# A change to a kernel

A Trainium2 kernel in Tile for eight cores. Each change is traced through the code before it is run; then its result is given, and at the end why.

## The inputs

From the reference program:

~~~python
D_MODEL = 1024
BATCH = 1
SEQ = 1024
DEPTH = 1
SSM_EXPAND = 2
SSM_D_INNER = SSM_EXPAND * D_MODEL
SSM_HEAD_DIM = 64
SSM_HEADS = SSM_D_INNER // SSM_HEAD_DIM
SSM_GROUPS = 8
SSM_STATE = 128
SSM_CONV = 4
SSM_CHUNK = 256
SSM_XBC = SSM_D_INNER + 2 * SSM_GROUPS * SSM_STATE
SC_WIDTH = D_MODEL
SC_CONV = 3
D_IN_PROJ = SSM_D_INNER + SSM_XBC + SSM_HEADS + 4 * SC_WIDTH
SPLIT_Z = SSM_D_INNER
SPLIT_XBC = SPLIT_Z + SSM_XBC
SPLIT_DT = SPLIT_XBC + SSM_HEADS
SPLIT_SCB = SPLIT_DT + SC_WIDTH
SPLIT_SCC = SPLIT_SCB + SC_WIDTH
SPLIT_SCX = SPLIT_SCC + SC_WIDTH
N_BRANCH = 2
DN_ALPHA = (2 * DEPTH) ** 0.25
DN_BETA = (8 * DEPTH) ** -0.25
LN_EPS = 1e-5
RMS_EPS = 1e-5
DT_MIN = 1e-3
DT_MAX = 1e-1
kernel_name = "hybrid_ssd_shortconv_gated_merge"
_drawn_inputs = setup_float32
def setup_float32(seed: int = 0) -> dict:
    key = jax.random.key(0)
    ks = jax.random.split(key, 20)
    f32 = jnp.float32
    nrm = lambda k, shape, sc: jax.random.normal(k, shape, f32) * sc
    u_dt = jax.random.uniform(ks[7], (DEPTH, SSM_HEADS), f32)
    dt0 = jnp.exp(u_dt * (math.log(DT_MAX) - math.log(DT_MIN)) + math.log(DT_MIN))
    dt_bias = dt0 + jnp.log(-jnp.expm1(-dt0))
    return {
        "x": nrm(ks[0], (BATCH, SEQ, D_MODEL), 1.0),
        "c": nrm(ks[1], (BATCH, D_MODEL), 1.0),
        "w_mod": nrm(ks[2], (DEPTH, D_MODEL, 3 * D_MODEL), 0.5 * D_MODEL ** -0.5),
        "b_mod": nrm(ks[3], (DEPTH, 3 * D_MODEL), 0.01),
        "w_in": nrm(ks[4], (DEPTH, D_MODEL, D_IN_PROJ), D_MODEL ** -0.5),
        "conv_ssm_w": nrm(ks[5], (DEPTH, SSM_CONV, SSM_XBC), SSM_CONV ** -0.5),
        "conv_ssm_b": nrm(ks[6], (DEPTH, SSM_XBC), 0.01),
        "dt_bias": dt_bias,
        "a_log": jnp.log(jax.random.uniform(ks[8], (DEPTH, SSM_HEADS), f32, 1.0, 16.0)),
        "d_skip": 1.0 + nrm(ks[9], (DEPTH, SSM_HEADS), 0.1),
        "ssm_norm_w": 1.0 + nrm(ks[10], (DEPTH, SSM_D_INNER), 0.1),
        "conv_sc_w": nrm(ks[11], (DEPTH, SC_CONV, SC_WIDTH), SC_CONV ** -0.5),
        "w_branch_a": nrm(ks[12], (DEPTH, SSM_D_INNER, D_MODEL), DN_BETA * SSM_D_INNER ** -0.5),
        "w_branch_b": nrm(ks[13], (DEPTH, SC_WIDTH, D_MODEL), DN_BETA * SC_WIDTH ** -0.5),
        "w_gate": nrm(ks[14], (DEPTH, D_MODEL, N_BRANCH * D_MODEL), D_MODEL ** -0.5),
        "b_gate": nrm(ks[15], (DEPTH, N_BRANCH * D_MODEL), 0.01),
        "w_out": nrm(ks[16], (DEPTH, D_MODEL, D_MODEL), DN_BETA * D_MODEL ** -0.5),
        "ln_g": 1.0 + nrm(ks[17], (DEPTH, D_MODEL), 0.1),
        "ln_b": nrm(ks[18], (DEPTH, D_MODEL), 0.01),
    }
def setup_float32(seed=0):
    import zlib
    import numpy as np
    out = dict(_drawn_inputs(seed))
    spreads = {}
    factors = {'b_mod': 8.0,
     'conv_ssm_b': 8.0,
     'd_skip': 8.0,
     'ssm_norm_w': 6.386,
     'b_gate': 30.065,
     'ln_b': 5.848}
    for name, (base, spread) in spreads.items():
        noise = np.random.default_rng([zlib.crc32(name.encode()), seed]).standard_normal(out[name].shape)
        drawn = base * np.exp(spread * noise) if base else spread * noise
        out[name] = __import__('jax').numpy.asarray(drawn.astype(out[name].dtype))
    for name, factor in factors.items():
        out[name] = (out[name] * factor).astype(out[name].dtype)
    return out
def setup_inputs():
    return {k: jnp.asarray(v).astype(jnp.bfloat16) for k, v in setup_float32(0).items()}
~~~

## The kernel

This version passes the check below.

~~~python
from concourse import mybir
import concourse.bass as bass
from concourse.libnrt import logical_to_physical_core_id, PhysicalAddress, get_fabric
A = mybir.AluOpType
AF = mybir.ActivationFunctionType
BF = mybir.dt.bfloat16
F32 = mybir.dt.float32
I32 = mybir.dt.int32
AX = mybir.AxisListType
SP = mybir.EngineType.SP
POOL = mybir.EngineType.Pool
ALPHA = 2.0 ** 0.25
ALLC = ("core_a", "core_b", "hbm")
def input_shard_spec():
    return {
        "c": (None, ALLC),
        "w_mod": (None, ALLC, None),
        "dt_bias": (None, ALLC),
        "a_log": (None, ALLC),
        "d_skip": (None, ALLC),
        "ssm_norm_w": (None, ALLC),
        "conv_sc_w": (None, None, ALLC),
    }
def core_address(logical, node):
    return PhysicalAddress.from_phys(
        logical_to_physical_core_id(logical, node, trn_type="TRN2"), node_id=node)
def route_mask(a, b):
    return get_fabric().get_dma_mask(a.rid, int(a.se_id), b.rid, int(b.se_id))
def kernel(tc, ins, outs):
    nc = tc.nc
    groups = [list(range(8))]
    V, S, P, T, SY = nc.vector, nc.scalar, nc.gpsimd, nc.tensor, nc.sync
    def after(a, b, sync=True):
        kind = mybir.DependencyClass.Sync if sync else mybir.DependencyClass.NoSync
        tc.add_manual_dep(a.ins, b.ins.name, mybir.DependencyInfo(kind, mybir.DependencyReason.DATA))
    with tc.sbuf_pool(name="keep", bufs=1) as kp, \
            tc.sbuf_pool(name="work", bufs=2) as wp, \
            tc.psum_pool(name="ps", bufs=1) as pp, \
            tc.manual_schedule(engines={SP}):
        def keep(name, shape, dt=BF):
            return kp.tile(shape, dt, name=name)
        def work(name, shape, dt=BF, bufs=2):
            return wp.tile(shape, dt, name=name, tag=name, bufs=bufs)
        def ps(tag, shape, dt=F32):
            return pp.tile(shape, dt, name="p_" + tag, tag=tag, bufs={"mm": 3, "tr": 2, "cs": 2, "y": 1}[tag])
        modall = keep("modall", [128, 8, 16], F32)
        gatall = keep("gatall", [128, 8, 8], F32)
        ub = keep("ub", [128, 2, 8, 512])
        uT = [ub[:, h] for h in range(2)]
        yrecv = [keep(f"yrecv{h}", [128, 8, 192]) for h in range(2)]
        wa_lo = keep("wa_lo", [128, 8, 1024])
        wa_hi = ub[:].rearrange("p h r f -> p (h r f)").rearrange("p (k n) -> p k n", k=8)
        wo = keep("wo", [128, 8, 1024])
        win = keep("win", [128, 10240])
        fin = [win[:, 4096 * h:4096 * h + 4096].rearrange("p (r f) -> p r f", r=8) for h in range(2)]
        shared = [modall[:], gatall[:]] + uT + [t[:] for t in yrecv]
        with tc.collective(replica_groups=groups, shared_outs=shared, sems=6) as cc:
            def broadcast(slot, out, src, **kw):
                inc = cc.remote_dma_broadcast_einops(out, src, remote_sem=cc.sems[slot], **kw)
                cc.wait_inc(cc.sems[slot], inc, acquire=[out])
            gather_all = dict(repeat="R p f -> S p R f")
            wmod = wo[:, 0:3, :].rearrange("p a b -> p (a b)")
            xo = keep("xo", [128, 1024])
            ccol = keep("ccol", [128, 1])
            S.dma_start(out=wmod[:, 0:1024], in_=ins["w_mod"][0, :, 0:1024])
            S.dma_start(out=ccol[:], in_=ins["c"].rearrange("o p -> p o"))
            S.dma_start(out=wmod[:, 1024:2048], in_=ins["w_mod"][0, :, 1024:2048])
            rows2 = keep("rows2", [45, 128])
            S.dma_start(out=rows2[0:24, :], in_=ins["b_mod"][0].rearrange("(k f) -> k f", f=128))
            S.dma_start(out=rows2[24:40, :], in_=ins["b_gate"][0].rearrange("(k f) -> k f", f=128))
            S.dma_start(out=rows2[40:43, :], in_=ins["conv_sc_w"][0])
            S.dma_start(out=rows2[43:45, :], in_=ins["ssm_norm_w"][0].rearrange("(k f) -> k f", f=128))
            pid = SY.partition_id()
            for h in range(2):
                SY.dma_start(out=xo[64 * h:64 * h + 64, :], in_=ins["x"][0, bass.ds(pid * 64 + 512 * h, 64), :])
            win_d = ins["w_in"][0].rearrange("(k p) n -> p k n", p=128)
            def load_win(off, base, n):
                t = win[:, off:off + 8 * n].rearrange("p (k n) -> p k n", k=8)
                return t, SY.dma_start(out=t, in_=win_d[:, :, bass.ds(pid * n + base, n)])
            w_xs, _ = load_win(0, 2048, 256)
            w_dt = keep("w_dt", [128, 8, 4])
            SY.dma_start(out=w_dt[:], in_=win_d[:, :, bass.ds(pid * 4 + 6144, 4)])
            rows = keep("rows", [20, 128])
            cw, cbi = ins["conv_ssm_w"][0], ins["conv_ssm_b"][0]
            for t in range(2):
                SY.dma_start(out=rows[4 * t:4 * t + 4, :], in_=cw[:, bass.ds(pid * 256 + 128 * t, 128)])
            SY.dma_start(out=rows[8:12, :], in_=cw[:, bass.ds(pid * 128 + 2048, 128)])
            SY.dma_start(out=rows[12:16, :], in_=cw[:, bass.ds(pid * 128 + 3072, 128)])
            SY.dma_start(out=rows[16:18, :], in_=cbi[bass.ds(pid * 256, 256)].rearrange("(k f) -> k f", f=128))
            SY.dma_start(out=rows[18:19, :], in_=cbi[bass.ds(pid * 128 + 2048, 128)].unsqueeze(0))
            SY.dma_start(out=rows[19:20, :], in_=cbi[bass.ds(pid * 128 + 3072, 128)].unsqueeze(0))
            hv = keep("hv", [128, 12])
            for q, nm in enumerate(("dt_bias", "a_log", "d_skip")):
                S.dma_start(out=hv[:, 4 * q:4 * q + 4], in_=ins[nm][0:1, :].broadcast_to([128, 4]))
            ident = keep("ident", [128, 128])
            triu = keep("triu", [128, 128])
            slow = keep("slow", [128, 128])
            ones = keep("ones", [128, 128])
            eps = keep("eps", [128, 1], F32)
            P.memset(ones[:], 1.0)
            def select(dst, src, op, step=1):
                P.affine_select(out=dst, in_=src, pattern=[[step, 128]], compare_op=op, fill=0.0,
                                base=0, channel_multiplier=-step)
            select(ident[:], ones[:], A.is_equal)
            V.memset(eps[:], 1e-5)
            def rsqrt(v, n, iters=2):
                sh = work("rs_sh", [128, 8], I32)
                y = work("rs_y", [128, 8], I32)
                hvv = work("rs_h", [128, 8], F32)
                t = work("rs_t", [128, 8], F32)
                V.tensor_scalar(sh[:, 0:n], v.bitcast(I32), 1, None, op0=A.logical_shift_right)
                V.tensor_scalar(y[:, 0:n], sh[:, 0:n], -1, 0x5F3759DF, op0=A.mult, op1=A.add)
                V.tensor_scalar(hvv[:, 0:n], v, -0.5, None, op0=A.mult)
                yf = y[:, 0:n].bitcast(F32)
                for _ in range(iters):
                    V.tensor_tensor(t[:, 0:n], yf, yf, op=A.mult)
                    V.tensor_tensor(t[:, 0:n], t[:, 0:n], hvv[:, 0:n], op=A.mult)
                    V.scalar_tensor_tensor(yf, t[:, 0:n], 1.5, yf, op0=A.add, op1=A.mult)
                return yf
            p_mod = ps("cs", [128, 24])
            modv = keep("modv", [128, 24], F32)
            for j in range(16):
                T.matmul(p_mod[:, j:j + 1], wmod[:, 128 * j:128 * j + 128], ccol[:], start=True, stop=True)
            modv_i = V.tensor_copy(modv[:, 0:16], p_mod[:, 0:16])
            broadcast(0, modall[:], modv[:, 0:16], **gather_all)
            st = keep("ln_st", [128, 12], F32)
            mv = keep("ln_mv", [128, 2], F32)
            r = keep("ln_r", [128, 1], F32)
            for q in range(2):
                V.bn_stats(st[:, 6 * q:6 * q + 6], xo[:, 512 * q:512 * q + 512])
            V.bn_aggr(mv[:], st[:])
            S.activation(r[:], mv[:, 1:2], AF.Ln, bias=eps[:])
            S.activation(r[:], r[:], AF.Exp, scale=-0.5)
            xn = keep("xn", [128, 1024])
            for q in range(2):
                V.tensor_scalar(xn[:, 512 * q:512 * q + 512], xo[:, 512 * q:512 * q + 512], mv[:, 0:1], r[:],
                                op0=A.subtract, op1=A.mult)
            pt = ps("tr", [128, 8, 128], BF)
            for k in range(8):
                T.transpose(pt[:, k, :], xn[:, 128 * k:128 * k + 128], ident[:])
            p_r2 = ps("tr", [128, 45], BF)
            T.transpose(p_r2[:], rows2[:], ident[0:45, 0:45])
            col2 = keep("col2", [128, 45], F32)
            V.tensor_copy(col2[:], p_r2[:])
            V.tensor_scalar(col2[:, 8:16], col2[:, 8:16], 1.0, None, op0=A.add)
            scw, nrm = col2[:, 40:43], col2[:, 43:45]
            bgb = keep("bgb", [128, 16])
            V.tensor_copy(bgb[:], col2[:, 24:40])
            ss_ = keep("ss_", [128, 16], F32)
            V.tensor_reduce(ss_[:], modall[:].rearrange("p r f -> p f r"), axis=AX.X, op=A.add)
            V.tensor_tensor(ss_[:], ss_[:], col2[:, 0:16], op=A.add)
            usend = keep("usend", [128, 2, 8, 64])
            last_u = None
            for h in range(2):
                for k in range(8):
                    src = pt[:, k, 64 * h:64 * h + 64]
                    if k % 3 != 2:
                        last_u = V.tensor_scalar(usend[:, h, k, :], src, ss_[:, 8 + k:9 + k], ss_[:, k:k + 1],
                                                 op0=A.mult, op1=A.add)
                    else:
                        S.activation(usend[:, h, k, :], src, AF.Identity, scale=ss_[:, 8 + k:9 + k],
                                     bias=ss_[:, k:k + 1])
                broadcast(1 + h, uT[h], usend[:, h].rearrange("p k t -> p (k t)"), **gather_all)
            uv = [u.rearrange("p r (k t) -> p r k t", t=64) for u in uT]
            w_B, ld = load_win(2048, 4096, 128)
            after(ld, modv_i)
            w_C, ld = load_win(3072, 5120, 128)
            after(ld, last_u)
            w_z, _ = load_win(4096, 0, 256)
            w_sc = [load_win(6144 + 1024 * q, 6176 + 1024 * q, 128)[0] for q in range(4)]
            wg = keep("wg", [128, 8, 2048])
            wgd = ins["w_gate"][0].rearrange("(k p) n -> p k n", p=128)
            SY.dma_start(out=wmod[:, 2048:3072], in_=ins["w_mod"][0, :, 2048:3072])
            for q in range(8):
                SY.dma_start(out=wg[:, :, 256 * q:256 * q + 256], in_=wgd[:, :, 256 * q:256 * q + 256])
            wb = keep("wb", [128, 8, 1024])
            wbd = ins["w_branch_b"][0].rearrange("(k p) n -> p k n", p=128)
            for q in range(4):
                SY.dma_start(out=wb[:, 2 * q:2 * q + 2, :], in_=wbd[:, 2 * q:2 * q + 2, :])
            wad = ins["w_branch_a"][0].rearrange("(k p) n -> p k n", p=128)
            for q in range(4):
                SY.dma_start(out=wa_lo[:, 2 * q:2 * q + 2, :], in_=wad[:, 2 * q:2 * q + 2, :])
            for j in range(16, 24):
                T.matmul(p_mod[:, j:j + 1], wmod[:, 128 * j:128 * j + 128], ccol[:], start=True, stop=True)
            V.tensor_copy(modv[:, 16:24], p_mod[:, 16:24])
            wod = ins["w_out"][0].rearrange("(k p) n -> p k n", p=128)
            for q in range(4):
                SY.dma_start(out=wo[:, 2 * q:2 * q + 2, :], in_=wod[:, 2 * q:2 * q + 2, :])
            lng = keep("lng", [128, 512])
            lnb = keep("lnb", [128, 512])
            for c in range(2):
                cs = slice(512 * c, 512 * c + 512)
                SY.dma_start(out=lng[64 * c:64 * c + 64, :], in_=ins["ln_g"][0:1, cs].broadcast_to([64, 512]))
                SY.dma_start(out=lnb[64 * c:64 * c + 64, :], in_=ins["ln_b"][0:1, cs].broadcast_to([64, 512]))
            select(triu[:], ones[:], A.is_ge)
            select(slow[:], ones[:], A.is_gt, -1)
            p_rows = ps("tr", [128, 20], BF)
            T.transpose(p_rows[:], rows[:], ident[0:20, 0:20])
            col = keep("col", [128, 20], F32)
            V.tensor_copy(col[:], p_rows[:])
            cxw = [[col[:, 4 * t + k:4 * t + k + 1] for k in range(4)] for t in range(4)]
            cxb = [col[:, 16 + t:17 + t] for t in range(4)]
            raw = [keep(f"raw{t}", [128, 515]) for t in range(4)]
            act = [keep(f"act{t}", [128, 1024]) for t in range(4)]
            cx = keep("cx", [128, 1026])
            for t in range(4):
                P.memset(raw[t][:, 0:3], 0.0)
            P.memset(cx[:, 0:2], 0.0)
            wx = [w_xs[:, :, 0:128], w_xs[:, :, 128:256], w_B, w_C]
            zg = keep("zg", [128, 8, 256])
            ysend = [keep(f"ysend{h}", [128, 8, 3, 64]) for h in range(2)]
            silu_gate = []
            def silu(out, in_):
                i = S.activation(out, in_, AF.Silu)
                for g in silu_gate:
                    after(i, g, sync=False)
                return i
            def b512(tag="b512", bufs=6):
                return work(tag, [128, 512], bufs=bufs)
            def proj(w, h):
                p = ps("mm", [128, 512])
                for k in range(8):
                    T.matmul(p[:], w[:, k, :], uv[h][:, :, k, :], start=k == 0, stop=k == 7)
                return p
            def conv_x(t, h):
                p = proj(wx[t], h)
                if h:
                    P.tensor_copy(raw[t][:, 0:3], raw[t][:, 512:515])
                S.activation(raw[t][:, 3:515], p[:], AF.Copy)
                acc = b512()
                S.activation(acc[:], p[:], AF.Identity, scale=cxw[t][3], bias=cxb[t])
                pr = b512("pr", 2)
                P.tensor_scalar(pr[:], raw[t][:, 0:512], cxw[t][0], None, op0=A.mult)
                for k in (2, 1):
                    nxt = b512()
                    V.scalar_tensor_tensor(nxt[:], raw[t][:, k:k + 512], cxw[t][k], acc[:],
                                           op0=A.mult, op1=A.add)
                    acc = nxt
                nxt = b512()
                V.tensor_tensor(nxt[:], acc[:], pr[:], op=A.add)
                return nxt
            def proj_z(h):
                for q in range(2):
                    p = ps("mm", [128, 2, 256])
                    for i in range(2):
                        tt = 4 * q + 2 * i
                        for k in range(8):
                            for c in range(2):
                                T.matmul(p[64 * c:64 * c + 64, i, :], uv[h][:, tt + c, k, :], w_z[:, k, :],
                                         start=k == 0, stop=k == 7)
                    j = 4 * h + 2 * q
                    silu(zg[:, j:j + 2, :], p[:])
            def proj_sc(h):
                o = 512 * h
                pc = proj(w_sc[1], h)
                scc = b512()
                S.activation(scc[:], pc[:], AF.Copy)
                px = proj(w_sc[2], h)
                V.tensor_tensor(cx[:, 2 + o:2 + o + 512], px[:], scc[:], op=A.mult)
                pg = proj(w_sc[3], h)
                g1 = b512()
                silu(g1[:], pg[:])
                acc = b512()
                V.tensor_scalar(acc[:], cx[:, o:o + 512], scw[:, 0:1], None, op0=A.mult)
                for k in range(1, 3):
                    nxt = b512()
                    V.scalar_tensor_tensor(nxt[:], cx[:, o + k:o + k + 512], scw[:, k:k + 1], acc[:],
                                           op0=A.mult, op1=A.add)
                    acc = nxt
                gv = b512()
                V.tensor_tensor(gv[:], g1[:], acc[:], op=A.mult)
                pb = proj(w_sc[0], h)
                V.tensor_tensor(ysend[h][:, :, 2, :], pb[:].rearrange("p (s t) -> p s t", t=64),
                                gv[:].rearrange("p (s t) -> p s t", t=64), op=A.mult)
            L = keep("L", [128, 8, 4, 128])
            def decays():
                p = ps("cs", [128, 8, 4])
                for j in range(8):
                    for k in range(8):
                        for c in range(2):
                            T.matmul(p[64 * c:64 * c + 64, j, :], uv[j // 4][:, 2 * (j % 4) + c, k, :], w_dt[:, k, :],
                                     start=k == 0, stop=k == 7)
                hvf = keep("hvf", [128, 12], F32)
                V.tensor_copy(hvf[:], hv[:])
                ea = keep("ea", [128, 4], F32)
                S.activation(ea[:], hvf[:, 4:8], AF.Exp)
                dtv = keep("dtv", [128, 8, 4], F32)
                bc = lambda ap: ap.unsqueeze(1).broadcast_to([128, 8, 4])
                V.tensor_tensor(dtv[:], p[:], bc(hvf[:, 0:4]), op=A.add)
                na = work("na", [128, 8, 4], F32)
                V.scalar_tensor_tensor(na[:], dtv[:], -1.0, dtv[:], op0=A.mult, op1=A.min)
                S.activation(na[:], na[:], AF.Exp)
                S.activation(na[:], na[:], AF.Ln, bias=1.0)
                V.scalar_tensor_tensor(dtv[:], dtv[:], 0.0, na[:], op0=A.max, op1=A.add)
                am = keep("am", [128, 8, 4])
                V.scalar_tensor_tensor(am[:], dtv[:], -1.0, bc(ea[:]), op0=A.mult, op1=A.mult)
                rhs = []
                for j in range(8):
                    rh = work("rh", [128, 4, 128])
                    (V if j < 5 else P).tensor_tensor(
                        rh[:], triu[:].unsqueeze(1).broadcast_to([128, 4, 128]),
                        am[:, j, :].unsqueeze(2).broadcast_to([128, 4, 128]), op=A.mult)
                    pseg = ps("cs", [128, 4, 128])
                    T.matmul(pseg[:], slow[:], rh[:], start=True, stop=True)
                    last = S.activation(L[:, j], pseg[:], AF.Exp)
                    if j == 0:
                        dth = keep("dth", [128, 8, 4])
                        V.tensor_copy(dth[:], dtv[:])
                        dsk = keep("dsk", [128, 4])
                        V.tensor_copy(dsk[:], hvf[:, 8:12])
                        p2 = ps("tr", [128, 3, 8, 4])
                        for q, m in enumerate((triu, ones, slow)):
                            T.matmul(p2[:, q], m[:], am[:], start=True, stop=True)
                        edt = keep("edt", [128, 3, 8, 4], F32)
                        S.activation(edt[:], p2[:], AF.Exp)
                        tob = keep("tob", [128, 8, 4])
                        V.tensor_copy(tob[:], edt[:, 2])
                silu_gate.append(last)
                return dth, dsk, edt, tob
            states = [None]
            def hb(ap, n=64):
                return ap.unsqueeze(2).broadcast_to([128, 4, n])
            def ssd_chunk(j, ybuf, ss, jj):
                cs = slice(128 * j, 128 * j + 128)
                ptr = ps("tr", [128, 3, 128], BF)
                for q, t in enumerate((0, 1, 2)):
                    T.transpose(ptr[:, q, :], act[t][:, cs], ident[:])
                xb = work("xb", [128, 3, 128])
                S.activation(xb[:], ptr[:], AF.Copy)
                x4 = xb[:, 0:2, :].rearrange("p a (b c) -> p (a b) c", c=64)
                xdt = work("xdt", [128, 4, 64])
                V.tensor_tensor(xdt[:], x4, hb(dth[:, j, :]), op=A.mult)
                xw = work("xw", [128, 4, 64])
                P.tensor_tensor(xw[:], xdt[:], hb(tob[:, j, :]), op=A.mult)
                xd = work("xd", [128, 4, 64])
                P.tensor_tensor(xd[:], x4, hb(dsk[:]), op=A.mult)
                pcs = ps("cs", [128, 128])
                T.matmul(pcs[:], act[2][:, cs], act[3][:, cs], start=True, stop=True)
                cbm = work("cbm", [128, 128])
                V.tensor_tensor(cbm[:], pcs[:], triu[:], op=A.mult)
                M = work("M", [128, 4, 128])
                V.tensor_tensor(M[:], L[:, j], cbm[:].unsqueeze(1).broadcast_to([128, 4, 128]), op=A.mult)
                py = ps("y", [128, 2, 4, 64])
                for h in range(4):
                    T.matmul(py[:, 0, h, :], M[:, h, :], xdt[:, h, :], start=True, stop=True)
                y1 = work("y1", [128, 4, 64])
                if j > 0:
                    T.matmul(py[:, 1], act[3][:, cs], states[-1][:], start=True, stop=True)
                    y0 = work("y0", [128, 4, 64])
                    V.tensor_tensor(y0[:], py[:, 1], hb(edt[:, 0, j, :]), op=A.mult)
                    P.tensor_tensor(xd[:], y0[:], xd[:], op=A.add)
                    V.tensor_tensor(y1[:], py[:, 0], xd[:], op=A.add)
                else:
                    V.tensor_tensor(y1[:], py[:, 0], xd[:], op=A.add)
                if j < 7:
                    psn = ps("cs", [128, 4, 64])
                    T.matmul(psn[:], xb[:, 2, :], xw[:], start=True, stop=True)
                    st = work("state", [128, 4, 64], bufs=3)
                    if j > 0:
                        sd = work("sd", [128, 4, 64], F32, bufs=1)
                        P.tensor_tensor(sd[:], states[-1][:], hb(edt[:, 1, j, :]), op=A.mult)
                        V.tensor_tensor(st[:], psn[:], sd[:], op=A.add)
                    else:
                        V.tensor_copy(st[:], psn[:])
                    states.append(st)
                V.tensor_tensor(ybuf[:, jj, :], y1[:].rearrange("p a b -> p (a b)"), zg[:, j, :], op=A.mult)
                sq = work("sq", [128, 256], bufs=1)
                S.activation(sq[:], ybuf[:, jj, :], AF.Square, accum_out=ss[:, jj:jj + 1])
            def ssd(h):
                ybuf = work("ybuf", [128, 4, 256], bufs=1)
                ss = work("ss", [128, 4], F32)
                for jj in range(4):
                    ssd_chunk(4 * h + jj, ybuf, ss, jj)
                ve = work("ss_e", [128, 4], F32)
                V.tensor_scalar(ve[:], ss[:], 1.0 / 256, 1e-5, op0=A.mult, op1=A.add)
                r = rsqrt(ve[:], 4)
                pt = ps("tr", [128, 2, 512], BF)
                for jj in range(4):
                    yn = work("yn", [128, 256])
                    V.tensor_scalar(yn[:], ybuf[:, jj, :], r[:, jj:jj + 1], None, op0=A.mult)
                    for c in range(2):
                        T.transpose(pt[:, c, 128 * jj:128 * jj + 128], yn[:, 128 * c:128 * c + 128], ident[:])
                for c in range(2):
                    S.activation(ysend[h][:, :, c, :], pt[:, c, :].rearrange("p (s t) -> p s t", t=64),
                                 AF.Copy, scale=nrm[:, c:c + 1])
            def exchange(h):
                broadcast(3 + h, yrecv[h][:], ysend[h][:].rearrange("p s c t -> p s (c t)"),
                          rearrange="R P S F -> S P R F")
            order = (0, 1, 2, 3)
            accs = [conv_x(t, 0) for t in order]
            dth, dsk, edt, tob = decays()
            for t in order:
                silu(act[t][:, 0:512], accs[t][:])
            proj_z(0)
            ssd(0)
            for t in order:
                a = conv_x(t, 1)
                silu(act[t][:, 512:1024], a[:])
            proj_z(1)
            ssd(1)
            proj_sc(0)
            exchange(0)
            proj_sc(1)
            for q in range(4):
                SY.dma_start(out=wa_hi[:, 2 * q:2 * q + 2, :], in_=wad[:, 8 + 2 * q:10 + 2 * q, :])
            exchange(1)
            broadcast(5, gatall[:], modv[:, 16:24], **gather_all)
            gat = keep("gat", [128, 8], F32)
            V.tensor_reduce(gat[:], gatall[:].rearrange("p r f -> p f r"), axis=AX.X, op=A.add)
            V.tensor_tensor(gat[:], gat[:], col2[:, 16:24], op=A.add)
            gbc = xn
            for c in range(2):
                pgb = ps("mm", [128, 4, 128])
                for k in range(4):
                    dg = work("dg", [128, 128])
                    V.tensor_scalar(dg[:], ident[:], gat[:, 4 * c + k:4 * c + k + 1], None, op0=A.mult)
                    T.matmul(pgb[:, k, :], ones[:], dg[:], start=True, stop=True)
                S.activation(gbc[:, 512 * c:512 * c + 512], pgb[:].rearrange("p a b -> p (a b)"), AF.Copy,
                             scale=0.5 / ALPHA)
            for k in range(8):
                (V if k < 4 else P).tensor_tensor(wo[:, k, :], wo[:, k, :], gbc[:], op=A.mult)
            pair = keep("pair", [128, 128], F32)
            P.memset(pair[:], 0.0)
            for base in (0, 64, -64):
                P.affine_select(out=pair[:], in_=pair[:], pattern=[[1, 128]], compare_op=A.not_equal,
                                fill=1.0 / 1024, base=base, channel_multiplier=-1)
            th = keep("gth", [128, 16, 128])
            for q in range(4):
                p = ps("mm", [128, 4, 128])
                for m in range(4):
                    cq = 128 * (4 * q + m)
                    for k in range(8):
                        T.matmul(p[:, m, :], wg[:, k, cq:cq + 128], usend[:, :, k, :], start=k == 0, stop=k == 7)
                V.tensor_tensor(p[:], p[:], bgb[:, 4 * q:4 * q + 4].unsqueeze(2).broadcast_to([128, 4, 128]),
                                op=A.add)
                S.activation(th[:, 4 * q:4 * q + 4, :], p[:], AF.Tanh, scale=0.5)
            def merge(h):
                ts = slice(64 * h, 64 * h + 64)
                yr = yrecv[h][:].rearrange("p r (c t) -> p r c t", t=64)
                po = ps("y", [128, 512])
                for c in range(2):
                    T.matmul(po[64 * c:64 * c + 64, :], ident[:, ts], xo[:, 512 * c:512 * c + 512],
                             start=True, stop=False)
                pb = ps("mm", [128, 8, 64])
                for m in range(8):
                    for r in range(8):
                        T.matmul(pb[:, m, :], wb[:, r, 128 * m:128 * m + 128], yr[:, r, 2, :],
                                 start=r == 0, stop=r == 7)
                mb = work("mb", [128, 8, 64])
                V.scalar_tensor_tensor(mb[:], th[:, 8:16, ts], 1.0, pb[:], op0=A.add, op1=A.mult)
                pa = ps("mm", [128, 8, 64])
                for m in range(8):
                    for k in range(16):
                        T.matmul(pa[:, m, :], (wa_lo if k < 8 else wa_hi)[:, k % 8, 128 * m:128 * m + 128], yr[:, k // 2, k % 2, :],
                                 start=k == 0, stop=k == 15)
                ma = work("ma", [128, 8, 64])
                V.scalar_tensor_tensor(ma[:], th[:, 0:8, ts], 1.0, pa[:], op0=A.add, op1=A.mult)
                mx = work("mx", [128, 8, 64])
                V.tensor_tensor(mx[:], ma[:], mb[:], op=A.add)
                for k in range(8):
                    for c in range(2):
                        T.matmul(po[64 * c:64 * c + 64, :], mx[:, k, :], wo[:, k, 512 * c:512 * c + 512],
                                 start=False, stop=k == 7)
                st = work("ost", [128, 2], F32)
                rr = work("o2", [128, 512], bufs=1)
                V.tensor_scalar(rr[:], po[:], 1.0, 0.0, op0=A.mult, op1=A.add, accum_out=st[:, 0:1])
                sq = work("osq", [128, 512], bufs=1)
                S.activation(sq[:], po[:], AF.Square, accum_out=st[:, 1:2])
                pst = ps("cs", [128, 2])
                T.matmul(pst[:], pair[:], st[:], start=True, stop=True)
                ms = work("oms", [128, 2], F32)
                V.tensor_copy(ms[:], pst[:])
                var = work("ovar", [128, 1], F32)
                V.scalar_tensor_tensor(var[:], ms[:, 0:1], ms[:, 0:1], ms[:, 1:2], op0=A.mult, op1=A.subtract)
                V.tensor_scalar(var[:], var[:], -1.0, 1e-5 / ALPHA ** 2, op0=A.mult, op1=A.add)
                r = rsqrt(var[:], 1)
                t2 = work("o3", [128, 512], bufs=1)
                V.tensor_scalar(t2[:], po[:], ms[:, 0:1], r, op0=A.subtract, op1=A.mult)
                V.tensor_tensor(t2[:], t2[:], lng[:], op=A.mult)
                ot = keep(f"ot{h}", [128, 512])
                V.tensor_tensor(ot[:], t2[:], lnb[:], op=A.add)
                return ot
            def store(cg, h, ot):
                recv = cg.sems[h]
                for arm in tc.SwitchCoreId([POOL]):
                    node = arm.node_id_4
                    r = arm.logical % 8
                    base = arm.logical - r
                    root = core_address(base, node)
                    cg.remote_dma(fin[h][:, r, :], ot[:], remote_sem=recv, pid=root.pnc, routing_id=root.rid,
                                  dma_engine_mask=route_mask(arm.pa, root))
                    if r == 0:
                        total = sum(bin(route_mask(core_address(base + q, node), root)).count("1")
                                    for q in range(8))
                        cg.wait_inc(recv, total, acquire=[fin[h]])
                od = outs[0][0].rearrange("(h r t) (c f) -> h c t r f", h=2, r=8, c=2)
                for c in range(2):
                    SY.dma_start(out=od[h, c], in_=fin[h][64 * c:64 * c + 64, :, :])
        with tc.collective(replica_groups=groups, shared_outs=fin, sems=2, stream="gather") as cg:
            for h in range(2):
                store(cg, h, merge(h))
~~~

## The check

Each version is built for the chip and then run in the instruction-level simulator with its race detector on. The run must end, and the outputs must be finite and agree with the reference within bounds. A version can fail by a data race, a semaphore race, a deadlock, NaN or inf, wrong values, a read of memory that it has not written, or a refusal by the build. The simulator fills memory that was never written with NaN and refuses most reads of bytes that still belong to an earlier tile. Tile gives a tile its slot at its first write; tiles of one tag take their slots in the order in which the code first writes them, while other ready work may be reordered; a deadlock over slots is found when the kernel is built.

## Change 1, to the kernel above

~~~diff
--- before.py
+++ after.py
@@ -67,9 +67,6 @@
             S.dma_start(out=wmod[:, 1024:2048], in_=ins["w_mod"][0, :, 1024:2048])
             rows2 = keep("rows2", [45, 128])
             S.dma_start(out=rows2[0:24, :], in_=ins["b_mod"][0].rearrange("(k f) -> k f", f=128))
-            S.dma_start(out=rows2[24:40, :], in_=ins["b_gate"][0].rearrange("(k f) -> k f", f=128))
-            S.dma_start(out=rows2[40:43, :], in_=ins["conv_sc_w"][0])
-            S.dma_start(out=rows2[43:45, :], in_=ins["ssm_norm_w"][0].rearrange("(k f) -> k f", f=128))
             pid = SY.partition_id()
             for h in range(2):
                 SY.dma_start(out=xo[64 * h:64 * h + 64, :], in_=ins["x"][0, bass.ds(pid * 64 + 512 * h, 64), :])
@@ -78,6 +75,9 @@
                 t = win[:, off:off + 8 * n].rearrange("p (k n) -> p k n", k=8)
                 return t, SY.dma_start(out=t, in_=win_d[:, :, bass.ds(pid * n + base, n)])
             w_xs, _ = load_win(0, 2048, 256)
+            SY.dma_start(out=rows2[24:40, :], in_=ins["b_gate"][0].rearrange("(k f) -> k f", f=128))
+            SY.dma_start(out=rows2[40:43, :], in_=ins["conv_sc_w"][0])
+            SY.dma_start(out=rows2[43:45, :], in_=ins["ssm_norm_w"][0].rearrange("(k f) -> k f", f=128))
             w_dt = keep("w_dt", [128, 8, 4])
             SY.dma_start(out=w_dt[:], in_=win_d[:, :, bass.ds(pid * 4 + 6144, 4)])
             rows = keep("rows", [20, 128])
@@ -91,18 +91,17 @@
             SY.dma_start(out=rows[19:20, :], in_=cbi[bass.ds(pid * 128 + 3072, 128)].unsqueeze(0))
             hv = keep("hv", [128, 12])
             for q, nm in enumerate(("dt_bias", "a_log", "d_skip")):
-                S.dma_start(out=hv[:, 4 * q:4 * q + 4], in_=ins[nm][0:1, :].broadcast_to([128, 4]))
+                SY.dma_start(out=hv[:, 4 * q:4 * q + 4], in_=ins[nm][0:1, :].broadcast_to([128, 4]))
+            SY.dma_start(out=wmod[:, 2048:3072], in_=ins["w_mod"][0, :, 2048:3072])
             ident = keep("ident", [128, 128])
             triu = keep("triu", [128, 128])
             slow = keep("slow", [128, 128])
             ones = keep("ones", [128, 128])
-            eps = keep("eps", [128, 1], F32)
             P.memset(ones[:], 1.0)
             def select(dst, src, op, step=1):
                 P.affine_select(out=dst, in_=src, pattern=[[step, 128]], compare_op=op, fill=0.0,
                                 base=0, channel_multiplier=-step)
             select(ident[:], ones[:], A.is_equal)
-            V.memset(eps[:], 1e-5)
             def rsqrt(v, n, iters=2):
                 sh = work("rs_sh", [128, 8], I32)
                 y = work("rs_y", [128, 8], I32)
@@ -125,20 +124,19 @@
             broadcast(0, modall[:], modv[:, 0:16], **gather_all)
             st = keep("ln_st", [128, 12], F32)
             mv = keep("ln_mv", [128, 2], F32)
-            r = keep("ln_r", [128, 1], F32)
             for q in range(2):
                 V.bn_stats(st[:, 6 * q:6 * q + 6], xo[:, 512 * q:512 * q + 512])
             V.bn_aggr(mv[:], st[:])
-            S.activation(r[:], mv[:, 1:2], AF.Ln, bias=eps[:])
-            S.activation(r[:], r[:], AF.Exp, scale=-0.5)
+            V.tensor_scalar(mv[:, 1:2], mv[:, 1:2], 1e-5, None, op0=A.add)
+            r = rsqrt(mv[:, 1:2], 1)
             xn = keep("xn", [128, 1024])
             for q in range(2):
-                V.tensor_scalar(xn[:, 512 * q:512 * q + 512], xo[:, 512 * q:512 * q + 512], mv[:, 0:1], r[:],
+                V.tensor_scalar(xn[:, 512 * q:512 * q + 512], xo[:, 512 * q:512 * q + 512], mv[:, 0:1], r,
                                 op0=A.subtract, op1=A.mult)
-            pt = ps("tr", [128, 8, 128], BF)
+            pts = [ps("tr", [128, 4, 128], BF) for _ in range(2)]
             for k in range(8):
-                T.transpose(pt[:, k, :], xn[:, 128 * k:128 * k + 128], ident[:])
-            p_r2 = ps("tr", [128, 45], BF)
+                T.transpose(pts[k % 2][:, k // 2, :], xn[:, 128 * k:128 * k + 128], ident[:])
+            p_r2 = ps("cs", [128, 45], BF)
             T.transpose(p_r2[:], rows2[:], ident[0:45, 0:45])
             col2 = keep("col2", [128, 45], F32)
             V.tensor_copy(col2[:], p_r2[:])
@@ -150,16 +148,15 @@
             V.tensor_reduce(ss_[:], modall[:].rearrange("p r f -> p f r"), axis=AX.X, op=A.add)
             V.tensor_tensor(ss_[:], ss_[:], col2[:, 0:16], op=A.add)
             usend = keep("usend", [128, 2, 8, 64])
-            last_u = None
+            for k in range(8):
+                src = pts[k % 2][:, k // 2, :].rearrange("p (h t) -> p h t", h=2)
+                if k % 2 == 0:
+                    last_u = V.tensor_scalar(usend[:, :, k, :], src, ss_[:, 8 + k:9 + k], ss_[:, k:k + 1],
+                                             op0=A.mult, op1=A.add)
+                else:
+                    S.activation(usend[:, :, k, :], src, AF.Identity, scale=ss_[:, 8 + k:9 + k],
+                                 bias=ss_[:, k:k + 1])
             for h in range(2):
-                for k in range(8):
-                    src = pt[:, k, 64 * h:64 * h + 64]
-                    if k % 3 != 2:
-                        last_u = V.tensor_scalar(usend[:, h, k, :], src, ss_[:, 8 + k:9 + k], ss_[:, k:k + 1],
-                                                 op0=A.mult, op1=A.add)
-                    else:
-                        S.activation(usend[:, h, k, :], src, AF.Identity, scale=ss_[:, 8 + k:9 + k],
-                                     bias=ss_[:, k:k + 1])
                 broadcast(1 + h, uT[h], usend[:, h].rearrange("p k t -> p (k t)"), **gather_all)
             uv = [u.rearrange("p r (k t) -> p r k t", t=64) for u in uT]
             w_B, ld = load_win(2048, 4096, 128)
@@ -170,7 +167,6 @@
             w_sc = [load_win(6144 + 1024 * q, 6176 + 1024 * q, 128)[0] for q in range(4)]
             wg = keep("wg", [128, 8, 2048])
             wgd = ins["w_gate"][0].rearrange("(k p) n -> p k n", p=128)
-            SY.dma_start(out=wmod[:, 2048:3072], in_=ins["w_mod"][0, :, 2048:3072])
             for q in range(8):
                 SY.dma_start(out=wg[:, :, 256 * q:256 * q + 256], in_=wgd[:, :, 256 * q:256 * q + 256])
             wb = keep("wb", [128, 8, 1024])
@@ -194,7 +190,7 @@
                 SY.dma_start(out=lnb[64 * c:64 * c + 64, :], in_=ins["ln_b"][0:1, cs].broadcast_to([64, 512]))
             select(triu[:], ones[:], A.is_ge)
             select(slow[:], ones[:], A.is_gt, -1)
-            p_rows = ps("tr", [128, 20], BF)
+            p_rows = ps("cs", [128, 20], BF)
             T.transpose(p_rows[:], rows[:], ident[0:20, 0:20])
             col = keep("col", [128, 20], F32)
             V.tensor_copy(col[:], p_rows[:])
@@ -229,16 +225,12 @@
                 S.activation(raw[t][:, 3:515], p[:], AF.Copy)
                 acc = b512()
                 S.activation(acc[:], p[:], AF.Identity, scale=cxw[t][3], bias=cxb[t])
-                pr = b512("pr", 2)
-                P.tensor_scalar(pr[:], raw[t][:, 0:512], cxw[t][0], None, op0=A.mult)
-                for k in (2, 1):
+                for k in (2, 1, 0):
                     nxt = b512()
                     V.scalar_tensor_tensor(nxt[:], raw[t][:, k:k + 512], cxw[t][k], acc[:],
                                            op0=A.mult, op1=A.add)
                     acc = nxt
-                nxt = b512()
-                V.tensor_tensor(nxt[:], acc[:], pr[:], op=A.add)
-                return nxt
+                return acc
             def proj_z(h):
                 for q in range(2):
                     p = ps("mm", [128, 2, 256])
@@ -282,16 +274,12 @@
                                      start=k == 0, stop=k == 7)
                 hvf = keep("hvf", [128, 12], F32)
                 V.tensor_copy(hvf[:], hv[:])
-                ea = keep("ea", [128, 4], F32)
-                S.activation(ea[:], hvf[:, 4:8], AF.Exp)
                 dtv = keep("dtv", [128, 8, 4], F32)
                 bc = lambda ap: ap.unsqueeze(1).broadcast_to([128, 8, 4])
                 V.tensor_tensor(dtv[:], p[:], bc(hvf[:, 0:4]), op=A.add)
-                na = work("na", [128, 8, 4], F32)
-                V.scalar_tensor_tensor(na[:], dtv[:], -1.0, dtv[:], op0=A.mult, op1=A.min)
-                S.activation(na[:], na[:], AF.Exp)
-                S.activation(na[:], na[:], AF.Ln, bias=1.0)
-                V.scalar_tensor_tensor(dtv[:], dtv[:], 0.0, na[:], op0=A.max, op1=A.add)
+                S.activation(dtv[:], dtv[:], AF.Softplus)
+                ea = keep("ea", [128, 4], F32)
+                S.activation(ea[:], hvf[:, 4:8], AF.Exp)
                 am = keep("am", [128, 8, 4])
                 V.scalar_tensor_tensor(am[:], dtv[:], -1.0, bc(ea[:]), op0=A.mult, op1=A.mult)
                 rhs = []
~~~

### Trace

**Step 1. The hunks in order.**
- Hunks 1 and 2: three loads into `rows2` (rows 24:40, 40:43, 43:45) move from the S queue to SY, after the `w_xs` load.
- Hunk 3: `hv` loads move to SY; the `wmod[:, 2048:3072]` load moves up; `eps` goes.
- Hunk 4: the layer-norm `Ln`/`Exp` pair becomes `rsqrt(mv[:, 1:2], 1)`; `pt` becomes two `tr` tiles; `p_r2` moves to tag `cs`.
- Hunk 5: `usend` is written for both halves per `k`, V on even, S on odd.
- Hunk 6: the old place of the third `wmod` load is removed.
- Hunk 7: `p_rows` moves to `cs`.
- Hunk 8: `conv_x` drops the Pool product `pr`; tap 0 goes to V.
- Hunk 9: softplus from `Exp`/`Ln` becomes one `AF.Softplus`; `ea` moves below it.

**Step 2. rows2 and hv on SY.** Is every row still written before `T.transpose(p_r2[:], rows2[:], ...)`? Rows 0:24 stay on S; 24:40 hold 16 rows of `b_gate` (2048/128), 40:43 three rows of the sharded `conv_sc_w`, 43:45 two rows of `ssm_norm_w` (256 per core). All 45 are covered. SP is scheduled by hand, so its order matters: the first SP instruction with an added wait is the `w_B` load, `after(ld, modv_i)`, and then `w_C`, `after(ld, last_u)`. `last_u` needs `ss_`, which needs `col2`, hence `rows2`. The new loads sit before both, so no cycle runs through SP. `hv[:, 4*q:4*q+4]` is three disjoint column groups, also before those waits. A different queue does not order completion, but the transpose and `hvf` copy depend on the tile writes, and semaphores for those are generated.

**Step 3. The early third of wmod.** `wmod` aliases `wo[:, 0:3, :]`, columns 2048:3072 being `wo[:, 2]`. Does anything still use those bytes earlier? The first use of `wo` is these loads. Its later writer, `SY.dma_start(out=wo[:, 2 * q:2 * q + 2, :]...)`, still comes in the text after the matmuls for j = 16..23, so the overwrite depends on those reads. Loading before `w_B` also removes a wait behind `last_u`. Matmuls 16..23 may now run earlier, in the bank of `p_mod` that V reads into `modv[:, 0:16]`. Same tile, same bank: the access is serialised. `start=True` clears bits, not data, as the Trainium skill's PSUM page says, so columns 0:16 survive. `modv[:, 16:24]` is disjoint from the columns being broadcast.

**Step 4. The rsqrt in the norm.** V adds 1e-5 to `mv[:, 1:2]` in place after `bn_aggr`, so the variance is written before the read. In `rsqrt`, n = 1: shift of the int32 view, `-sh + 0x5F3759DF`, then two Newton passes `(y*y*(-0.5v) + 1.5)*y`, which has the correct sign. The classic seed is off by about 3.4%; one pass leaves about 0.18%. The add goes through fp32, rounding the integer near 1.6e9 to a multiple of 128, relative 1e-5. The result lands in `xn`, bf16, whose own step is up to 0.4%. Every core applies the identical formula. Is `r` legal as a scalar? It is a `[128,1]` F32 view with the same dtype as `mv[:, 0:1]`. `rs_*` have two slots, and the first call's last reader is the second `xn` instruction. `eps` and the old `r` tile have no other reader in the text: `ssd` and `merge` define their own `r`.

**Step 5. Two transposed tiles.** `pts[0]` and `pts[1]` take both `tr` slots, each 4·128·2 = 1024 bytes, inside a 2 KiB bank. k = 0 goes to `pts[0][:,0]`, k = 3 to `pts[1][:,1]`, k = 7 to `pts[1][:,3]`; the readers use the same `k % 2`, `k // 2`. The source view is `[128, 2, 64]` and the destination `usend[:, :, k, :]` is `[128, 2, 64]`. Token column 64h+t goes to half h, as before. Could V and S collide in PSUM? V touches only `pts[0]` and S only `pts[1]`, separate banks. Transposes pair 2-byte elements; 128 contiguous columns starting at multiples of 256 bytes keep the pairs aligned. Broadcast `1 + h` follows all 16 written pieces. The next `tr` writer is `p2`, which waits for the `usend` reads; nothing feeding `usend` needs a third `tr` slot.

**Step 6. Tag cs as a cycle?** First writes: `p_mod`, `p_r2`, `p_rows`, the `p` of `decays`, then `pseg`. Two slots. `p_mod` holds one until `modv[:, 16:24]` is copied; `p_r2` takes the other and is freed by the `col2` copy. `p_rows` needs one freed slot: `col2` needs only `rows2` and `ident`, so it comes. `decays` needs another: either `p_rows` after `col`, or `p_mod`, whose last input is now loaded early. None of these releases waits for a later `cs` tile, so the chain drains. Banks total 3+2+2+1 = 8, unchanged.

**Step 7. conv_x.** Tiles per call: `acc` plus three `nxt`, four from `b512`, where earlier there were also four. With t = 3, three results held plus one accumulator and one `nxt` is five of six live, and slots come from the free pool. Taps 2, 1, 0 read `raw[t][:, k:k+512]`: k = 0 covers 0:512, with 0:3 from the memset or the copy. For h = 1 the Pool copy into 0:3 must follow the half-0 tap-0 read on V; the overlap is in one tile and tracked. Tap 3 still comes from PSUM with the bias. Rounding count matches. Returning `acc` returns the last `nxt`.

**Step 8. Softplus.** `S.activation(dtv[:], dtv[:], AF.Softplus)` runs in place over F32 written by V, and the next V reader `am` depends on it. Mathematically max(x,0)+ln(1+exp(-|x|)) is softplus. Is the function available? The printed kernel never used it; the Trainium skill's list of functions ends in an ellipsis and does not name it, and it warns that a function missing from the active set gives garbage, normally prevented by the inserted load. No line settles membership, so this stays open. `ea` is written before `am` uses it. `silu_gate` still receives `last`, an ACT instruction before any gated `Silu`.

**Step 9. Weighing.** Space shrinks (`pr`, `na`, `eps` and `ln_r` go). The slot, bank, ordering and index checks close. The riskiest new memory access is the split `pts` read, closed by the matching `pts[k % 2][:, k // 2, :]` on both sides. The remaining doubt is whether `AF.Softplus` is accepted and evaluated; a failure there would most likely be a refusal. The forecast is a pass.

Verdict before the run: it passes the check (chance of passing: 77 in 100).

### Result

The version passed the check.

## Why change 1 passed

A near version deadlocked:

~~~text
concourse.bass_interp.DeadlockException: Deadlock detected!
Tile p_tr_205 (needed by I-206, InstMatmult from kernel.py::140) is waiting for a slot of tag 'tr' of pool 'ps' (bufs=2); all of that tag's slots are held by p_tr_195, p_tr_196.
If the tiles on a line above must be live at the same time, raise bufs= for their tag or give some of them another tag.
Core 0, ins I-208, InstTensorCopy from kernel.py::142 deadlocked waiting for instruction I-206, InstMatmult from kernel.py::140 to complete in instruction I-208
Core 0, ins I-209, InstTensorScalarPtr from kernel.py::143 deadlocked waiting for instruction I-208, InstTensorCopy from kernel.py::142 to complete in instruction I-209
[cut]
~~~

From that version to this one:

~~~diff
--- before.py
+++ after.py
@@ -137,5 +137,5 @@
             for k in range(8):
                 T.transpose(pts[k % 2][:, k // 2, :], xn[:, 128 * k:128 * k + 128], ident[:])
-            p_r2 = ps("tr", [128, 45], BF)
+            p_r2 = ps("cs", [128, 45], BF)
             T.transpose(p_r2[:], rows2[:], ident[0:45, 0:45])
             col2 = keep("col2", [128, 45], F32)
@@ -191,5 +191,5 @@
             select(triu[:], ones[:], A.is_ge)
             select(slow[:], ones[:], A.is_gt, -1)
-            p_rows = ps("tr", [128, 20], BF)
+            p_rows = ps("cs", [128, 20], BF)
             T.transpose(p_rows[:], rows[:], ident[0:20, 0:20])
             col = keep("col", [128, 20], F32)
~~~

The tightest place is tag `tr`, which has `bufs` of 2. `pts = [ps("tr", [128, 4, 128], BF) for _ in range(2)]` takes both slots. They are freed only by the reads that fill `usend`. Those reads use `ss_`, which adds `col2[:, 0:16]`, and `col2` is the copy of `p_r2`. A `p_r2` under `tr` would therefore wait for a release that waits for `p_r2` itself.

`p_r2 = ps("cs", [128, 45], BF)` keeps it right: `p_mod` holds one `cs` slot and `p_r2` takes the other. Copying it into `col2` frees that slot for `p_rows`.

The near version kept `ps("tr", [128, 45], BF)`. Its message says `p_tr_205`, needed by I-206, waits while all slots are held by `p_tr_195` and `p_tr_196`. By the diff's line numbers, line 140 of the near version is `T.transpose(p_r2[:], rows2[:], ident[0:45, 0:45])`, so `p_tr_205` is `p_r2`; the two holders are the `pts`, the only `tr` tiles before it. I-208 and I-209, at lines 142 and 143, are the `col2` copy and the `tensor_scalar` after it.

In the kernel before change 1 a single `pt` held one `tr` slot, leaving the other to `p_r2`, which protected the same line. `p_rows` feeds nothing that frees `pts`, so its tag alone would likely close no cycle (not run). The deciding rule, that tiles of one tag share its slots, comes from the message and the code.

The trace in hindsight. Steps 5 and 6 decided it: both `tr` slots are taken by `pts`, "nothing feeding `usend` needs a third `tr` slot", and `p_r2` fits in `cs` and drains.

Step 4 is false in "its own step is up to 0.4%": bf16 spacing reaches 1/128, about 0.78%, and 0.39% is the rounding error. The "16 written pieces" of step 5 come from 8 instructions, each of which writes a piece in both halves. Step 7 is false in "Rounding count matches": formerly five bf16 results (`acc`, `pr`, two taps, the sum), now four.

Step 8 left the availability of `AF.Softplus` open; the pass settles that the build and simulator accept it, nothing about the chip.

To carry over. When a change splits one PSUM tile into two of the same tag, recount the tag's slots and check whether any value needed to release those tiles passes through another tile of that tag.
